# A change to a kernel

A Trainium2 kernel in raw Bass. Each change is traced through the code before it is run; then its result is given, and at the end why.

## The inputs

From the reference program:

~~~python
D_MODEL = 1024
BATCH = 1
SEQ = 512
DEPTH = 2
HEAD_DIM = 64
N_ATTN_HEADS = 8
ATTN_WIDTH = N_ATTN_HEADS * HEAD_DIM
DILATED_PATTERNS = ((128, 1), (512, 4), (2048, 16))
ROPE_THETA = 10000.0
NEG_INF = -1e30
N_DELTA_HEADS = 4
DELTA_DK = 128
DELTA_DV = 128
DELTA_K_WIDTH = N_DELTA_HEADS * DELTA_DK
DELTA_V_WIDTH = N_DELTA_HEADS * DELTA_DV
DELTA_CONV = 4
DELTA_CHUNK = 64
MIX_WIDTH = ATTN_WIDTH + DELTA_V_WIDTH
IN_COLS = 3 * ATTN_WIDTH + 2 * DELTA_K_WIDTH + 2 * DELTA_V_WIDTH + 2 * N_DELTA_HEADS
D_FF = 2816
FFN_CONV = 3
EPS = 1e-6
CHUNK = 64
POOL_WIDTH = D_MODEL // 2
POOL_WINDOWS = (2, 4, 8, 16)
N_POOL_GROUPS = len(POOL_WINDOWS)
POOL_GROUP = POOL_WIDTH // N_POOL_GROUPS
ATTN_WIDTH_2 = D_MODEL - POOL_WIDTH
N_HEADS = ATTN_WIDTH_2 // HEAD_DIM
ROPE_DIM = HEAD_DIM // 4
ROPE_THETA_2 = 500000.0
IDX_HEADS = 8
IDX_DIM = 64
IDX_ROPE_DIM = IDX_DIM // 4
TOPK_MAX = 256
Q_BLOCK = 64
D_FF_2 = 4 * D_MODEL
IN_WIDTH = sum(SPLITS)
def setup_inputs(seed=0):
    out = dict(first_inputs(seed))
    for name, value in second_inputs(seed + 1).items():
        if name != "x":
            out[name + "_2"] = value
    return out
def setup_inputs(seed=0):
    import zlib
    import numpy as np
    out = dict(_drawn_inputs(seed))
    spreads = {}
    factors = {'ffn_conv_b': 3.306,
     'g_pre_mix_2': 3.429,
     'pool_scale_2': 4.934,
     'g_post_mix_2': 4.716,
     'g_pre_ffn_2': 4.478,
     'g_post_ffn_2': 5.022}
    for name, (base, spread) in spreads.items():
        noise = np.random.default_rng([zlib.crc32(name.encode()), seed]).standard_normal(out[name].shape)
        drawn = base * np.exp(spread * noise) if base else spread * noise
        out[name] = __import__('jax').numpy.asarray(drawn.astype(out[name].dtype))
    for name, factor in factors.items():
        out[name] = (out[name] * factor).astype(out[name].dtype)
    return out
~~~

## The kernel

This version passes the check below. Parts that the changes do not touch are left out, as marked.

~~~python
from contextlib import ExitStack
import math
import numpy as np
import concourse.bass as bass
from concourse import mybir
F32 = mybir.dt.float32
F32R = mybir.dt.float32r
I32 = mybir.dt.int32
ALU = mybir.AluOpType
ACT = mybir.ActivationFunctionType
AX_X = mybir.AxisListType.X
P = 128
S = 512
D = 1024
KD = D // P
NT = S // P
LAYERS = 2
EPS = 1e-6
NEG = -1e30
REMOVED = -3e38
H1 = 8
HD = 64
HN = 4
CH = 64
NCH = S // CH
FF1 = 2816
NJ = FF1 // P
DCONV, FCONV = 4, 3
TOPK = 128
FF2 = 4096
# ... lines 31 to 41 stand in the diff
N_H1, N_ATT1, N_DN1, N_HF1, N_HID1 = 0, 8, 12, 16, 24
N_H2, N_PD2, N_PY2, N_ATT2, N_HF2, N_HID2 = 0, 8, 12, 16, 20, 28
PIECES = (24 + NJ, 28 + NH2)
N_HF = (N_HF1, N_HF2)
N_MIX = (16, 20)
SLOTS = 2 * 4 * NT + 3
PRE = 23
ATT_SPLIT = (14, 25)
def mixer_order():
    def spread(steps, n0, n1):
        out, n = [], n0
        for i, step in enumerate(steps):
            while n < n1 and (n - n0) * len(steps) <= i * (n1 - n0):
                out.append(("att", n, 0))
                n += 1
            out.append(step)
        return out + [("att", m, 0) for m in range(n, n1)]
    scans = [[("scan", c, j) for c in range(4 * pair, 4 * pair + 4) for j in range(3)] for pair in range(2)]
    second = []
    for k in range(PRE):
        second += [("pre", 1, k)] + scans[0][k - 1:k] * (1 <= k <= 12)
    first = [("small", 0, 0)] + [("pre", 0, k) for k in range(PRE)]
    return (spread(first, 0, ATT_SPLIT[0]) + spread(second, *ATT_SPLIT) + spread(scans[1], ATT_SPLIT[1], SLOTS))
ORDER = mixer_order()
EVENT_OF = {}
for _kind, _a, _k in ORDER:
    if _kind == "small":
        EVENT_OF["small"] = len(EVENT_OF)
    elif _kind == "pre":
        for _t in (2 * _a, 2 * _a + 1):
            EVENT_OF["pre", _t, _k] = len(EVENT_OF)
    elif _kind == "scan":
        EVENT_OF["scan", _a, _k] = len(EVENT_OF)
EVENTS = len(EVENT_OF)
def ev_pre(t, k):
    return EVENT_OF["pre", t, k]
def ev_scan(c, j):
    return EVENT_OF["scan", c, j]
IX_AT, _y = {}, 0
for _u, _n in ((6, 3), (7, 6), (8, 6), (9, 6), (10, 6), (11, 5)):
    IX_AT[_u] = tuple(range(_y, _y + _n))
    _y += _n
assert _y == 32
TOP_AT, _r = {}, 0
for _u, _n in ((9, 1), (10, 1), (11, 1), (12, 1), (13, 1), (14, 2), (15, 2), (16, 2), (17, 2), (18, 2), (19, 1)):
# ... lines 87 to 93 stand in the diff
         ("cos1", S), ("sin1", S), ("count", S), ("turn1", P), ("turn2", P),
         ("upto", P), ("even", 1), ("odd", 1), ("causal", P), ("level", 6 * P), ("icnt", 16)]
CAT, _o = {}, 0
for _n, _w in CONST:
    CAT[_n] = (_o, _w)
    _o += _w
CONST_W = _o
CONST_FIRST = CAT["cos1"][0]
PAR1 = [("pre", 8), ("post", 8), ("preff", 8), ("postff", 8), ("dconv", 12 * DCONV), ("dnorm", 1),
        ("alog", 4), ("dt", 4), ("fconv", 2 * NJ * FCONV), ("fbias", 2 * NJ), ("gates", KD * 8)]
PAR2 = [("pre", 8), ("post", 8), ("preff", 8), ("postff", 8), ("pscale", 4), ("gates", KD * 8)]
def offsets(table):
    at, o = {}, 0
    for n, w in table:
        at[n] = (o, w)
        o += w
    return at, o
PA1, PAR1_W = offsets(PAR1)
PA2, PAR2_W = offsets(PAR2)
PAR_W = max(PAR1_W, PAR2_W)
def constants():
    c = np.zeros((P, CONST_W), np.float32)
    def put(name, v):
        o, w = CAT[name]
        c[:, o:o + w] = v
    p = np.arange(P)
    inv = (1.0 / (np.float32(10000.0) ** (np.arange(0, HD, 2, dtype=np.float32) / np.float32(HD)))).astype(np.float32)
    ang = inv[(p % 64) % 32][:, None] * np.arange(S, dtype=np.float32)[None]
    put("cos1", np.cos(ang))
    put("sin1", np.sin(ang))
    dist = p[:, None] - (np.arange(S)[None] - (S - P))
    count = ((dist >= 0) & (dist <= 128)).astype(np.float64) + ((dist >= 0) & (dist % 4 == 0)) + ((dist >= 0) & (dist % 16 == 0))
    put("count", np.where(count > 0, np.log(np.maximum(count, 1)), NEG))
    for name, half, rot in (("turn1", 32, 64), ("turn2", 8, 16)):
        m = np.zeros((P, P), np.float32)
# ... lines 129 to 135 left out
    put("ident", np.eye(P))
# ... lines 137 to 142 left out
    put("causal", np.where(same & (j <= i), 0.0, NEG))
    put("level", np.concatenate([(i // (2 * b) == j // (2 * b)) & (i // b % 2 == 1) & (j // b % 2 == 0)
                                 for b in (1, 2, 4, 8, 16, 32)], axis=1))
    put("icnt", 1.0 / np.arange(1, 17, dtype=np.float32))
    f = (np.float32(500000.0) ** (-np.arange(8, dtype=np.float32) / np.float32(8))).astype(np.float32)
    put("invf", np.where(p % 64 < 16, f[p % 8], 0.0)[:, None])
# ... lines 149 to 155 left out
        self.sem = ctx.enter_context(nc.semaphore(name))
        self.per, self.credit = per, credit
    def at(self, w, k):
        return self.credit + (LAYERS * self.per[0] if w.b else 0) + w.L * self.per[w.b] + k
# ... lines 160 to 162 left out
def build(nc, d):
    ctx = ExitStack()
    with ctx:
        def sb(name, shape, dt, c=ctx):
            return c.enter_context(nc.sbuf_tensor(name, shape, dt))
        def signal(name, first, second, credit=0):
            return Signal(ctx, nc, name, (first, second), credit)
# ... lines 170 to 218 left out
        with ExitStack() as share:
# ... lines 220 to 228 left out
            pdH = sb("pdH", [P, 4, S], F32R, share)
            pdL = sb("pdL", [P, 4, S], F32R, share)
# ... lines 231 to 240 left out
        ACC = bank[0:2]
# ... lines 242 to 244 left out
        PT, OA, TRO = bank[5:8]
        def cst(name, a=0, b=None):
            o, n = CAT[name]
            return const[:, o + a:o + (n if b is None else b)]
# ... lines 249 to 253 left out
        loaded = [signal(f"loaded{s}", 16 * U1 // 2, 16 * U2 // 2) for s in range(2)]
        w_hi = signal("w_hi", U1, U2, 2)
        w_lo = signal("w_lo", U1, U2, 2)
        unit_done = signal("unit_done", U1, U2, 2)
# ... lines 258 to 287 left out
        pv_done = signal("pv_done", 32, 32)
        oa_read = signal("oa_read", 32, 32)
        tro_done = signal("tro_done", 16, 16)
        conv_in = signal("conv_in", 12, 0)
        dn_act = signal("dn_act", 12, 0)
        l2_copied = signal("l2_copied", 8, 0)
        l2_rstd = signal("l2_rstd", 2, 0)
        l2_done = signal("l2_done", 2, 0)
        dn_root = signal("dn_root", 1, 0)
        dn_inv = signal("dn_inv", 1, 0)
        dn_rstd = signal("dn_rstd", 4, 0)
        z_ready = signal("z_ready", 4, 0)
        gate_a = signal("gate_a", 1, 0)
        gate_b = signal("gate_b", 1, 0)
        g_ready = signal("g_ready", 1, 0)
        kd_in = signal("kd_in", 1, 0)
        kd_out = signal("kd_out", 1, 0)
        state_zero = signal("state_zero", 1, 0)
        d_done = signal("d_done", EVENTS, 0)
        d_free = [signal(f"d_free{b}", len(range(b, EVENTS, 3)), 0) for b in range(3)]
        gr_exp = signal("gr_exp", 4, 0)
        e_in = signal("e_in", 4, 0)
        e_ready = signal("e_ready", 4, 0)
        qdec_ready = signal("qdec_ready", 4, 0)
        xt_ready = signal("xt_ready", 4, 0)
        lt_ready = signal("lt_ready", 20, 0)
        glu_in = signal("glu_in", 2 * NJ, 0)
        gelu_done = signal("gelu_done", NJ, 0)
# ... lines 316 to 321 stand in the diff
        x_in = [ctx.enter_context(nc.semaphore(f"x_in{q}")) for q in range(4)]
        pos_in = ctx.enter_context(nc.semaphore("pos_in"))
        rope_sin_in = ctx.enter_context(nc.semaphore("rope_sin_in"))
        rope_ready = ctx.enter_context(nc.semaphore("rope_ready"))
        stored = ctx.enter_context(nc.semaphore("stored"))
        def heads(ap):
            return ap.rearrange("p (h c) -> p h c", c=P)
        def state_of(c):
            return sq[:, 0, :].rearrange("p (h c) -> p h c", c=P) if c % 2 else state[:, :, :]
        def per_head(ap, n=P):
            return ap.unsqueeze(2).broadcast_to([P, HN, n])
        def over_heads(ap, h=HN):
            return ap.unsqueeze(1).broadcast_to([P, h, ap.shape[-1]])
        def gcol(a, b=None):
            return gv[:, a:a + 16 if b is None else b]
        BA, XA, AX, E1, EBV, SP_, BETA, G_, SM, KDI, KD_, EG, GLB, BG, EA = (
            0, 32, 48, 64, 80, 96, 112, 128, 144, 208, 224, 240, 256, 288, 304)
        def tile4(a, t):
            return gv[:, a + 4 * t:a + 4 * t + 4]
        ATT = ((qT1, kT1, v1, sc1, pt1, ao1, st1, 0, N_ATT1), (qT2, kT2, v2, sc2, pt2, ao2, st2, 4, N_ATT2))
        MX, NMX, SUM, RS = 0, 4, 8, 12
        def bias_of(b, i):
            if b == 0:
                return cst("count", S - P * (i + 1), S)
            o = P * (i * (i + 1) // 2)
            return bias2[:, o:o + P * (i + 1)]
        def att_step(n):
# ... lines 349 to 366 left out
        DSTAT = bank[3:7]
# ... lines 368 to 380 left out
        def _(sp):
# ... lines 382 to 386 left out
            for s in range(2):
                load(Where(0, 0), d["w0"][s], 0, s)
# ... lines 389 to 391 left out
            with sp.Fori(1, U1 // 2) as i:
                for s in range(2):
                    load(Where(0, 0), d["w0"][i * 2 + s], i, s)
# ... lines 395 to 400 left out
            for s in range(2):
                load(Where(1, LAYERS), d["w1"][s], 0, s)
# ... lines 403 to 410 left out
        def _(pool):
            for ring in (w_lo, piece_lo):
                pool.nop().then_inc(ring.sem, ring.credit)
            def w_low(w, i2, s):
                pool.wait_ge(w_hi.sem, w_hi.at(w, 2 * i2 + s + 1))
                pool.wait_ge(unit_done.sem, unit_done.at(w, 2 * i2 + s - 1))
                pool.tensor_tensor(wL[:, s, :], raw[:, s, :], wH[:, s, :].bitcast(F32),
                                   ALU.subtract).then_inc(w_lo.sem, 1)
            def next_low(w, i2, s):
                w_low(w, i2 + 1, s)
# ... lines 421 to 443 left out
            with pool.Fori(0, LAYERS) as L:
# ... lines 445 to 447 left out
                for u in range(28):
                    if u == 1:
                        pool.wait_ge(const_rest, 16)
                    next_low(w, u // 2, u % 2)
# ... lines 452 to 466 left out
                with pool.Fori(0, 4) as i:
                    for s in range(2):
                        next_low(w, 14 + i, s)
                residual_odd(w, 0)
                norm_pieces(w, N_HF1)
                with pool.Fori(0, NJ // 2) as i:
                    for q in range(2):
                        for s in range(2):
                            next_low(w, 18 + i * 2 + q, s)
                        piece_low(w, N_HID1 + i * 2 + q, q, hidL1[:, bass.ds(i * 2 + q, 1), :],
                                  hidH1[:, bass.ds(i * 2 + q, 1), :])
                with pool.Fori(0, 12) as i:
                    for s in range(2):
                        next_low(w, 40 + i, s)
                residual_odd(w, 1)
            with pool.Fori(0, LAYERS) as L:
                w = Where(1, L)
                layer_params(w)
                norm_pieces(w, N_H2)
                for u in range(21):
                    next_low(w, u // 2, u % 2)
                    j = turn_of(1, u)
                    if j is not None and j < N_ROT[1]:
                        pool.wait_ge(acc_free[u % 2].sem, acc_free[u % 2].at(w, u // 2 + 1))
                        pool.wait_ge(turn_done.sem, turn_done.at(w, j - 1))
                        pool.tensor_tensor(pt2[:, j % 2, :], turn_src(1, j), rope2[:, 0, :],
                                           ALU.mult).then_inc(cos_done.sem, 1)
                    if 0 < u - POOL_U <= 4:
# ... lines 495 to 520 stand in the diff
            for ring in (w_hi, unit_done, *acc_free, sq_used, sc_read, turn_done, ix_used):
                act.nop().then_inc(ring.sem, ring.credit)
            def w_high(w, i2, s):
                act.wait_ge(loaded[s].sem, loaded[s].at(w, 16 * (i2 + 1)))
                act.wait_ge(unit_done.sem, unit_done.at(w, 2 * i2 + s - 1))
                act.activation(wH[:, s, :], raw[:, s, :], ACT.Copy).then_inc(w_hi.sem, 1)
            def next_high(w, i2, s):
                w_high(w, i2 + 1, s)
            def use_table(name):
                act.preload_act_table_set(name)
            def unit_wait(w, i2, s):
                act.wait_ge(unit_done.sem, unit_done.at(w, 2 * i2 + s + 1))
            def piece_high(w, n, s, dst, shape=lambda ap: ap):
                act.wait_ge(piece_ready.sem, piece_ready.at(w, n + 1))
                act.activation(dst, shape(piece[:, s, :]), ACT.Copy).then_inc(piece_hi.sem, 1)
            def square(w, r, s, src):
                act.wait_ge(sq_used.sem, sq_used.at(w, r - 1))
                act.activation(sq[:, s, :], src, ACT.Square).then_inc(sq_ready.sem, 1)
            def output_root(w, half):
                act.wait_ge(out_summed.sem, out_summed.at(w, half + 1))
                act.activation(root[:, 0, 0:NT], TRO[:, 0:NT], ACT.Sqrt, bias=cst("eps"),
                               scale=1.0 / D).then_inc(root_ready.sem, 1)
                use_table("natural_log")
            def norm(w, r0, half, n0, x0):
                for k in range(KD):
                    act.wait_ge(x_ready[k % 2].sem, x_ready[k % 2].at(w, x0 // 2 + k // 2 + 1))
                    square(w, r0 + k, k % 2, x[:, k, :])
                if half == 0:
# ... lines 549 to 563 left out
            def turn_input(w, j, i2, s, bank_i, a2, scale):
                unit_wait(w, i2, s)
# ... lines 566 to 586 left out
            def out_unit(w, i, s, j2, r, a2, bank_i):
                unit_wait(w, j2, s)
                square(w, r, s, ACC[bank_i][:, :])
                act.activation(MT[w.b][:, bass.ds(i, 1), :], ACC[bank_i][:, :], ACT.Copy)
                act.drain().then_inc(acc_free[bank_i].sem, 1)
                next_high(w, j2, s)
# ... lines 593 to 609 left out
            for q in range(4):
                act.wait_ge(x_in[q], 16)
                for m in range(2):
                    act.nop().then_inc(x_ready[m].sem, 1)
            with act.Fori(0, LAYERS) as L:
                w = Where(0, L)
                norm(w, 0, 0, N_H1, -KD)
                for u in range(28):
# ... lines 618 to 621 left out
                    elif u < 24:
# ... lines 623 to 625 left out
                        unit_wait(w, u // 2, u % 2)
                        act.activation(xconv(c), ACC[u % 2][:, :], ACT.Copy,
                                       scale=prm(w, "dconv", 4 * c + 3, 4 * c + 4)).then_inc(conv_in.sem, 1)
                    else:
                        unit_wait(w, u // 2, u % 2)
                        act.activation(zT[:, u - 24, :], ACC[u % 2][:, :], ACT.Copy).then_inc(acc_free[u % 2].sem, 1)
                    next_high(w, u // 2, u % 2)
# ... lines 633 to 701 left out
                with act.Fori(0, 4) as i:
                    for s in range(2):
                        out_unit(w, i * 2 + s, s, i + 14, i * 2 + 20 + s, i + 14, s)
# ... lines 705 to 707 left out
                with act.Fori(0, NJ // 2) as i:
                    for q in range(2):
                        i2 = i * 2 + q + 18
                        for s in range(2):
                            unit_wait(w, i2, s)
# ... lines 713 to 715 left out
                            next_high(w, i2, s)
# ... lines 717 to 722 left out
                with act.Fori(0, 4) as i:
                    for m in range(2):
                        for u in range(2):
                            y = 3 * m + u
                            next_high(w, i * 3 + 40 + y // 2, y % 2)
                        y = 3 * m + 2
                        unit_wait(w, i * 3 + 40 + y // 2, y % 2)
                        square(w, i * 2 + 36 + m, m, ACC[m][:, :])
                        act.activation(mT1[:, bass.ds(i * 2 + m, 1), :], ACC[m][:, :], ACT.Copy)
                        act.drain().then_inc(acc_free[m].sem, 1)
                        next_high(w, i * 3 + 40 + y // 2, y % 2)
                output_root(w, 1)
            with act.Fori(0, LAYERS) as L:
                w = Where(1, L)
                norm(w, 0, 0, N_H2, -KD)
                for u in range(21):
                    for y in IX_AT.get(u, ()):
                        wd = P * (y // 8 + 1)
                        act.wait_ge(ix_done.sem, ix_done.at(w, y + 1))
                        act.wait_ge(ix_used.sem, ix_used.at(w, y - 1))
                        act.activation(ir[:, y % 2, 0:wd], (PT, OA)[y % 2][:, 0:wd], ACT.Relu,
                                       scale=HD ** -0.5).then_inc(ix_relu.sem, 1)
                    j = turn_of(1, u)
                    if j is not None:
                        turn_input(w, j, u // 2, u % 2, u % 2, u // 2, HD ** -0.5 if 5 <= j < 9 else 1.0)
                    else:
                        g = u - POOL_U
                        unit_wait(w, u // 2, u % 2)
                        if g >= 2:
                            act.wait_ge(piece_ready.sem, piece_ready.at(w, N_PD2 + g - 1))
                        act.activation(pu[:, g % 2, :], ACC[u % 2][:, :], ACT.Copy).then_inc(acc_free[u % 2].sem, 1)
                    next_high(w, u // 2, u % 2)
                    if 0 < u - POOL_U <= 4:
# ... lines 756 to 794 stand in the diff
            def new_piece(w, n):
                dve.wait_ge(piece_lo.sem, piece_lo.at(w, n - 1))
            def norm(w, half, n0, name):
                if half == 0:
                    dve.wait_ge(par_in.sem, par_in.at(w, 1))
                dve.wait_ge(rstd_ready.sem, rstd_ready.at(w, half + 1))
                for k in range(KD):
                    new_piece(w, n0 + k)
                    dve.scalar_tensor_tensor(piece[:, k % 2, :], x[:, k, :], prm(w, name, k, k + 1),
                                             rstd[:, :], ALU.mult, ALU.mult).then_inc(piece_ready.sem, 1)
            def sum_output(w, k, r0, of_bank=None):
                dve.memset(SQ_SUM[w.b][:, :], 0.0)
                dve.drain()
                with dve.Fori(0, KD // 2) as i:
                    for m in range(2):
                        if of_bank:
                            of_bank(i, m)
                        dve.wait_ge(sq_ready.sem, sq_ready.at(w, i * 2 + r0 + m + 1))
                        dve.tensor_tensor(SQ_SUM[w.b][:, :], SQ_SUM[w.b][:, :], sq[:, m, :], ALU.add).then_inc(sq_used.sem, 1)
                        dve.drain()
                dve.drain().then_inc(sq_summed.sem, 1)
            def copy_gates(w):
                dve.wait_ge(gates_raw.sem, gates_raw.at(w, 1))
                dve.tensor_copy(gates_place(w.b), TRO[0:8, :]).then_inc(gates_copied.sem, 1)
            def residual(w, half, name):
                m = MT[w.b]
                dve.wait_ge(root_ready.sem, root_ready.at(w, half + 1))
                dve.reciprocal(root[:, 1, 0:NT], root[:, 0, 0:NT]).then_inc(root_inv.sem, 1)
# ... lines 823 to 878 left out
            def convolve(w, c):
                u = c + 12
                dve.wait_ge(conv_in.sem, conv_in.at(w, c + 1))
                for lag in (1, 2, 3):
                    last = dve.scalar_tensor_tensor(xconv(c)[:, lag:S], ACC[u % 2][:, 0:S - lag],
# ... lines 884 to 924 left out
            def delta_pre(w, t, k):
                e = ev_pre(t, k)
                psum, free = heads(DB[e % 3][:, :]), d_free[e % 3].sem
                E, A, X, XT = (r[t % 2][:, :, :] for r in (eb, ab, xb, xtb))
# ... lines 929 to 1008 left out
            with dve.Fori(0, LAYERS) as L:
# ... lines 1010 to 1051 left out
                with dve.Fori(0, NJ // 2) as i:
                    for q in range(2):
                        for s in range(2):
                            buf = mT1[:, 2 * q + s, :]
                            dve.wait_ge(glu_in.sem, glu_in.at(w, i * 4 + 2 * q + s + 1))
                            for lag in (1, 2):
                                last = dve.scalar_tensor_tensor(
# ... lines 1059 to 1087 left out
            def top_round(rounds):
# ... lines 1089 to 1094 left out
                for i in [i for i, r in rounds if r == TOPK // 8 - 1]:
# ... lines 1096 to 1105 left out
            def pool_window(w, g):
# ... lines 1107 to 1111 left out
                    lag, dst = 1 << step, sc2[:, step % 2, :]
                    dve.tensor_tensor(dst[:, lag:S], src[:, lag:S], src[:, 0:S - lag], ALU.add)
                    dve.tensor_copy(dst[:, 0:lag], src[:, 0:lag])
                    dve.drain()
                    src = dst
                other = sc2[:, (g + 1) % 2, 0:win]
                dve.tensor_tensor(other, src[:, 0:win], cst("icnt", 0, win), ALU.mult)
                new_piece(w, N_PD2 + g)
                dve.scalar_tensor_tensor(piece[:, g % 2, :], src, 1.0 / win, u, ALU.mult, ALU.subtract)
                dve.drain()
                dve.tensor_tensor(piece[:, g % 2, 0:win], other, u[:, 0:win], ALU.subtract)
                dve.drain().then_inc(piece_ready.sem, 1)
            with dve.Fori(0, LAYERS) as L:
                w = Where(1, L)
                norm(w, 0, N_H2, "pre")
                dve.wait_ge(rope_ready, 1)
                for u in range(21):
                    if u == 0:
                        copy_gates(w)
                    if u == 2:
                        gate_scale(w)
                    for n, y in enumerate(IX_AT.get(u + 1, ())):
                        index_score(w, y)
                    j = turn_of(1, u)
                    if j is not None:
                        turn_finish(w, j)
                    else:
                        pool_window(w, u - POOL_U)
# ... lines 1140 to 1147 stand in the diff
                    dve.drain().then_inc(piece_ready.sem, 1)
                for n in range(SLOTS):
                    attention(w, n)
                    if n in TOP_STEPS:
                        top_round(TOP_STEPS[n])
                sum_output(w, 0, 8)
                residual(w, 0, "post")
                norm(w, 1, N_HF2, "preff")
                for c in range(FCHUNKS):
                    with dve.Fori(0, HCH // 2) as i:
                        for s in range(2):
                            bk = (33 + s) % 2
                            dve.wait_ge(acc_free[bk].sem, acc_free[bk].at(w, i + 12 * c + 16 + s + 1))
                            new_piece(w, i * 2 + N_HID2 + HCH * c + s)
                            dve.tensor_tensor(piece[:, s, :], relu[:, s, :], relu[:, s, :],
# ... lines 1163 to 1169 stand in the diff
                residual(w, 1, "postff")
        @block.tensor
        def _(pe):
            pe.wait_ge(const_in, 16)
            ident = cst("ident")
            def unit(w, i2, s, bk, a2, tiles, rhs_hi, rhs_lo, first=True, last=True, pieces=None, w0=0, done=True,
                     between=(), whole=(0, 0)):
                pe.wait_ge(w_lo.sem, w_lo.at(w, 2 * i2 + s + 1))
                if first:
                    pe.wait_ge(acc_free[bk].sem, acc_free[bk].at(w, a2))
                for k in range(tiles):
                    if pieces is not None:
                        n = whole[1] if whole[0] <= k < whole[1] else k + 1
                        pe.wait_ge(piece_lo.sem, piece_lo.at(w, pieces + n))
                    c = (w0 + k) * P
                    for j, (wt, rhs) in enumerate(((wH, rhs_hi(k)), (wL, rhs_hi(k)), (wH, rhs_lo(k)))):
                        mm = pe.matmul(ACC[bk][:, :], wt[:, s, c:c + P], rhs, start=first and k == 0 and j == 0,
                                       stop=last and k == tiles - 1 and j == 2)
# ... lines 1188 to 1195 stand in the diff
                return hL[:, k, :]
            def token_sums(out, squares, **group):
                for t in range(NT):
                    mm = pe.matmul(out(t), squares[:, t * P:t * P + P], cst("ones", 0, 1), **group)
                return mm
            def norm_sum(w, r0):
                for k in range(KD):
                    pe.wait_ge(sq_ready.sem, sq_ready.at(w, r0 + k + 1))
                    pe.matmul(STAT[:, :], cst("ones"), sq[:, k % 2, :], start=k == 0,
                              stop=k == KD - 1).then_inc(sq_used.sem, 1)
            def output_sum(w, half):
                pe.wait_ge(sq_summed.sem, sq_summed.at(w, half + 1))
                token_sums(lambda t: TRO[:, t:t + 1], SQ_SUM[w.b], start=True, stop=True).then_inc(out_summed.sem, 1)
                pe.wait_ge(root_inv.sem, root_inv.at(w, half + 1))
                for t in range(NT):
                    mm = pe.matmul(PT[:, t * P:t * P + P], root[:, 1, t:t + 1].broadcast_to([P, P]), ident,
                                   start=True, stop=True)
                mm.then_inc(spread.sem, 1)
            def l2_sum(w, c):
                if c == 0:
                    pe.wait_ge(stat_free.sem, stat_free.at(w, 1))
                else:
                    pe.wait_ge(l2_copied.sem, l2_copied.at(w, c))
                pe.wait_ge(sq_ready.sem, sq_ready.at(w, 8 + c + 1))
                pe.matmul(STAT[:, :], cst("ones"), sq[:, c % 2, :], start=True, stop=True).then_inc(sq_used.sem, 1)
            def index_logits(w, y):
                i, h = y // 8, y % 8
                if y == 0:
# ... lines 1224 to 1240 left out
            def narrow(w):
                pe.wait_ge(gw_lo.sem, gw_lo.at(w, 1))
                for k in range(KD):
                    for j, (a, g) in enumerate(((hH, gwH), (hH, gwL), (hL, gwH))):
                        mm = pe.matmul(TRO[0:8, :], g[:, k * 8:k * 8 + 8], a[:, k, :],
                                       start=k == 0 and j == 0, stop=k == KD - 1 and j == 2)
                mm.then_inc(gates_raw.sem, 1)
# ... lines 1248 to 1251 left out
            def attention(w, n):
# ... lines 1253 to 1271 left out
                if 0 <= m < 32:
# ... lines 1273 to 1276 left out
                    for j in range(i + 1):
                        mm = pe.matmul(OA[:, 0:HD], pt[:, m % 2, j * P:j * P + P],
                                       v[:, j, (2 * f + h) * HD:(2 * f + h) * HD + HD], start=j == 0, stop=j == i)
                    mm.then_inc(pv_done.sem, 1)
# ... lines 1281 to 1294 left out
            def delta_small(w):
# ... lines 1296 to 1301 left out
                for i, name in enumerate(("even", "odd")):
                    pe.matmul(out[i * CH:i * CH + CH, 16:32], cst(name).broadcast_to([P, CH]), gcol(G_, G_ + 16),
                              start=True, stop=True)
                    mm = pe.matmul(out[:, 32 + 16 * i:48 + 16 * i], cst(name).broadcast_to([P, P]),
                                   gcol(G_, G_ + 16), start=True, stop=True)
                mm.then_inc(d_done.sem, 1)
            def delta_pre(w, t, k):
# ... lines 1309 to 1316 left out
                LT, A, X, XT, M = (r[t % 2] for r in (eb, ab, xb, xtb, mb))
# ... lines 1318 to 1343 left out
                for h in range(HN):
                    o = out[:, h * P:h * P + P]
                    if h in two:
                        mm = pe.matmul(o, two[h][0], two[h][1], start=True, stop=True)
                    elif k == 4:
                        mm = pe.transpose(o, XT[:, h, :], ident)
                    else:
                        mm = pe.transpose(o, (dk if k == 19 else dv)[:, h, tc], ident)
                mm.then_inc(d_done.sem, 1)
            def delta_scan(w, c, j):
# ... lines 1354 to 1357 left out
                if j == 0:
# ... lines 1359 to 1362 left out
                    for h in range(HN):
                        mm = pe.matmul(out[p0:p0 + CH, h * P:h * P + P], dk[:, h, cc], old[:, h, :],
                                       start=True, stop=True)
                elif j == 1:
                    out = start(w, e, ev_scan(c, 0))
                    for h in range(HN):
                        mm = pe.matmul(out[:, h * P:h * P + P], kdec[p0:p0 + CH, t, h, :], vn[p0:p0 + CH, h, :],
                                       start=True, stop=True)
                else:
                    out = start(w, e)
                    pe.wait_ge(qdec_ready.sem, qdec_ready.at(w, t + 1))
                    for h in range(HN):
                        o = out[:, h * CH:h * CH + CH]
                        pe.matmul(o, old[:, h, :], dq[:, h, cc], start=True, stop=False)
                        mm = pe.matmul(o, vn[p0:p0 + CH, h, :], qkT[p0:p0 + CH, t, h, p0:p0 + CH],
                                       start=False, stop=True)
                mm.then_inc(d_done.sem, 1)
            with pe.Fori(0, LAYERS) as L:
                w = Where(0, L)
                norm_sum(w, 0)
                for u in range(28):
                    unit(w, u // 2, u % 2, u % 2, u // 2, KD, h_hi, h_lo, pieces=N_H1 if u == 0 else None)
# ... lines 1385 to 1413 left out
                for h in range(HN):
                    for t in range(NT):
                        mm = pe.matmul(DSTAT[h][:, t * P:t * P + P],
                                       root[:, 1, 4 * t + h:4 * t + h + 1].broadcast_to([P, P]), ident,
                                       start=True, stop=True)
                    mm.then_inc(dn_rstd.sem, 1)
                with pe.Fori(0, KD // 2) as i:
                    for s in range(2):
                        unit(w, i + 14, s, s, i + 14, KD, h_hi, h_lo, pieces=(N_ATT1, None)[s], whole=(0, 4))
                output_sum(w, 0)
                norm_sum(w, 28)
                with pe.Fori(0, NJ) as i:
                    for s in range(2):
                        unit(w, i + 18, s, s, i + 18, KD, h_hi, h_lo, pieces=(N_HF1, None)[s])
                with pe.Fori(0, KD // 2) as i:
                    for m in range(2):
                        for u in range(3):
                            y = 3 * m + u
                            unit(w, i * 3 + 40 + y // 2, y % 2, m, i + 40, min(8, NJ - 8 * u),
                                 lambda k, u=u: hidH1[:, 8 * u + k, :], lambda k, u=u: hidL1[:, 8 * u + k, :],
                                 first=u == 0, last=u == 2, pieces=N_HID1 + 8 * u if m == 0 else None)
                output_sum(w, 1)
            with pe.Fori(0, LAYERS) as L:
                w = Where(1, L)
                norm_sum(w, 0)
                for u in range(21):
                    unit(w, u // 2, u % 2, u % 2, u // 2, KD, h_hi, h_lo, pieces=N_H2 if u == 0 else None,
                         between=[lambda y=y: index_logits(w, y) for y in IX_AT.get(u, ())])
                    if u == 2:
                        pe.wait_ge(gates_copied.sem, gates_copied.at(w, 1))
                    if u and turn_of(1, u - 1) is not None:
                        turn(w, turn_of(1, u - 1))
                    if u == 0:
                        narrow(w)
                    if u == 2:
# ... lines 1449 to 1474 stand in the diff
                output_sum(w, 1)
def tiles(a):
    return a.reshape(a.shape[0] // P, P, a.shape[1]).transpose(1, 0, 2)
def unit_of(a):
    u = tiles(a).reshape(P, -1)
    return np.pad(u, ((0, 0), (0, KD * P - u.shape[1])))
def columns(a, order):
    return [unit_of(a[:, c * P:c * P + P]) for c in order]
def channel_cols(a):
    return a.reshape(-1, P).T
def kernel(**inputs):
    import concourse.bacc as bacc
    from concourse.bass_utils import run_bass_kernel_spmd
    z = {k: np.ascontiguousarray(v) for k, v in inputs.items()}
    interleave = [c for j in range(NJ) for c in (j, NJ + j)]
    w0, w1, par0, par1 = [], [], [], []
    for l in range(LAYERS):
        win = z["w_in"][l]
        w0 += columns(win, range(28)) + columns(z["w_out"][l], range(KD)) + columns(z["ffn_w_in"][l], interleave)
        down = z["ffn_w_out"][l]
        for m in range(KD):
            w0 += [unit_of(down[r * P:min(r + 8, NJ) * P, m * P:m * P + P]) for r in (0, 8, 16)]
        fconv = z["ffn_conv_w"][l].reshape(FCONV, 2 * NJ, P)[:, interleave]
        par0.append(np.concatenate([
            channel_cols(z["norm_pre_mix"][l]), channel_cols(z["norm_post_mix"][l]),
            channel_cols(z["norm_pre_ffn"][l]), channel_cols(z["norm_post_ffn"][l]),
            z["dn_conv_w"][l].reshape(DCONV, 12, P).transpose(2, 1, 0).reshape(P, -1),
            z["dn_norm_w"][l][:, None],
            np.broadcast_to(z["dn_a_log"][l], (P, 4)), np.broadcast_to(z["dn_dt_bias"][l], (P, 4)),
            fconv.transpose(2, 1, 0).reshape(P, -1),
            z["ffn_conv_b"][l].reshape(2 * NJ, P)[interleave].T,
            tiles(win[:, 28 * P:]).reshape(P, -1)], axis=1))
        win = z["w_in_2"][l]
        ik = win[:, 20 * P:20 * P + 64]
# ... lines 1509 to 1515 stand in the diff
            down = z["w_ff2_2"][l][HCH * P * c:HCH * P * (c + 1)]
            for m in range(KD):
                w1 += [unit_of(down[r * D:r * D + D, m * P:m * P + P]) for r in range(2)]
        par1.append(np.concatenate([
            channel_cols(z["g_pre_mix_2"][l]), channel_cols(z["g_post_mix_2"][l]),
            channel_cols(z["g_pre_ffn_2"][l]), channel_cols(z["g_post_ffn_2"][l]),
            channel_cols(z["pool_scale_2"][l]), tiles(win[:, 20 * P + 64:]).reshape(P, -1)], axis=1))
    arrays = {
        "x_dram": np.ascontiguousarray(tiles(z["x"][0].T)),
        "w0_dram": np.stack(w0), "w1_dram": np.stack(w1),
        "par_dram": np.stack([np.pad(p, ((0, 0), (0, PAR_W - p.shape[1]))) for p in (*par0, *par1, par1[-1])]),
        "pos_dram": z["positions_2"][0], "const_dram": constants(),
    }
    nc = bacc.Bacc("TRN2", target_bir_lowering=False, num_devices=1)
    d = {n[:-5]: nc.dram_tensor(n, a.shape, mybir.dt.from_np(a.dtype), kind="ExternalInput").ap()
         for n, a in arrays.items()}
    d["out"] = nc.dram_tensor("out_dram", (P, KD, S), F32, kind="ExternalOutput").ap()
    build(nc, d)
    r = run_bass_kernel_spmd(nc, [arrays], core_ids=[0])
    out = r.results[0]["out_dram"]
    return np.ascontiguousarray(out.transpose(1, 0, 2).reshape(D, S).T).reshape(1, S, D)
~~~

## The check

Each version is built for the chip and then run in the instruction-level simulator with its race detector on. The run must end, and the outputs must be finite and agree with the reference within bounds. A version can fail by a data race, a semaphore race, a deadlock, NaN or inf, wrong values, a read of memory that it has not written, or a refusal by the build. The simulator fills memory that was never written with NaN and refuses most reads of bytes that still belong to an earlier tile.

## Change 1, to the kernel above

~~~diff
--- before.py
+++ after.py
@@ -31,11 +31,11 @@
 NH2 = FF2 // P
 HCH = 16
 FCHUNKS = NH2 // HCH
-U_IN = (28, 24)
+U_IN = (28, 22)
 U_OUT = (8, 8)
 POOL_U = 5
 U1 = 28 + 8 + 2 * NJ + 3 * KD
-U2 = 24 + 8 + NH2 + 2 * KD * FCHUNKS
+U2 = 22 + 8 + NH2 + 2 * KD * FCHUNKS
 UNITS = (U1, U2)
 G_IN = (28, 25)
 GROUPS = (28 + 8 + 2 * NJ + KD, 25 + 8 + NH2 + KD * FCHUNKS)
@@ -87,7 +87,11 @@
     TOP_AT[_u] = [[(1, r), (2, r)] for r in range(_r, _r + _n)]
     _r += _n
 assert _r == TOPK // 8
-TOP_STEPS = {n: [(3, n - 1)] for n in range(1, TOPK // 8 + 1)}
+_r = 0
+for _u, _n in ((17, 1), (18, 0), (19, 1), (20, 3)):
+    TOP_AT.setdefault(_u, []).extend([(3, r)] for r in range(_r, _r + _n))
+    _r += _n
+TOP_STEPS = {2 * (r - _r) + 1: [(3, r)] for r in range(_r, TOPK // 8)}
 TWO_PI = (6.28125, 0.0019350051879882812, 2 * math.pi - 6.28125 - 0.0019350051879882812)
 PI_BELOW = 3.1415925
 CONST = [("ident", P), ("ones", P), ("invf", 1), ("eps", 1), ("one", 1), ("qscale", 1), ("halfpi", 1),
@@ -316,6 +320,7 @@
         ix_done = signal("ix_done", 0, 32)
         ix_relu = signal("ix_relu", 0, 32)
         ix_used = signal("ix_used", 0, 32, 2)
+        pool_done = signal("pool_done", 0, 4)
         cos_done = signal("cos_done", 0, 13)
         const_in = ctx.enter_context(nc.semaphore("const_in"))
         const_rest = ctx.enter_context(nc.semaphore("const_rest"))
@@ -495,26 +500,24 @@
                         g = u - POOL_U - 1
                         piece_low(w, N_PD2 + g, g % 2, pdL[:, g, :], pdH[:, g, :])
                 for g in range(4):
-                    if g != 1:
-                        u = (21, 21, 22, 23)[g]
-                        next_low(w, u // 2, u % 2)
                     piece_low(w, N_PY2 + g, g % 2, hL[:, g, :], hH[:, g, :])
+                next_low(w, 10, 1)
                 for f in range(4):
                     piece_low(w, N_ATT2 + f, f % 2, att_place(w, f, hL), att_place(w, f, hH), heads)
                 with pool.Fori(0, 4) as i:
                     for s in range(2):
-                        next_low(w, 12 + i, s)
+                        next_low(w, 11 + i, s)
                 residual_odd(w, 0)
                 norm_pieces(w, N_HF2)
                 for c in range(FCHUNKS):
                     with pool.Fori(0, HCH // 2) as i:
                         for s in range(2):
-                            next_low(w, 16 + 16 * c + i, s)
+                            next_low(w, 15 + 16 * c + i, s)
                             piece_low(w, N_HID2 + HCH * c + i * 2 + s, s, hidL2[:, bass.ds(i * 2 + s, 1), :],
                                       hidH2[:, bass.ds(i * 2 + s, 1), :])
                     with pool.Fori(0, KD) as i:
                         for s in range(2):
-                            next_low(w, 24 + 16 * c + i, s)
+                            next_low(w, 23 + 16 * c + i, s)
                 residual_odd(w, 1)
         @block.scalar
         def _(act):
@@ -756,39 +759,37 @@
                         g = u - POOL_U - 1
                         piece_high(w, N_PD2 + g, g % 2, pdH[:, g, :])
                 for g in range(4):
-                    if g != 1:
-                        u = (21, 21, 22, 23)[g]
-                        next_high(w, u // 2, u % 2)
                     piece_high(w, N_PY2 + g, g % 2, hH[:, g, :])
+                next_high(w, 10, 1)
                 use_table("exp_and_others")
                 for n in range(SLOTS):
                     attention(w, n)
                 use_table("sqrt_and_others")
                 with act.Fori(0, 4) as i:
                     for s in range(2):
-                        out_unit(w, i * 2 + s, s, i + 12, i * 2 + 8 + s, i + 12, (25 + s) % 2)
+                        out_unit(w, i * 2 + s, s, i + 11, i * 2 + 8 + s, i + 12, (25 + s) % 2)
                 output_root(w, 0)
                 norm(w, 16, 1, N_HF2, 0)
                 for c in range(FCHUNKS):
                     with act.Fori(0, HCH // 2) as i:
                         for s in range(2):
                             bk = (33 + s) % 2
-                            unit_wait(w, i + 16 + 16 * c, s)
+                            unit_wait(w, i + 15 + 16 * c, s)
                             act.activation(relu[:, s, :], ACC[bk][:, :], ACT.Relu).then_inc(acc_free[bk].sem, 1)
-                            next_high(w, i + 16 + 16 * c, s)
+                            next_high(w, i + 15 + 16 * c, s)
                             piece_high(w, N_HID2 + HCH * c + i * 2 + s, s, hidH2[:, bass.ds(i * 2 + s, 1), :])
                     with act.Fori(0, KD // 2) as i:
                         for m in range(2):
                             bk = (49 + m) % 2
-                            next_high(w, i * 2 + 24 + 16 * c + m, 0)
-                            unit_wait(w, i * 2 + 24 + 16 * c + m, 1)
+                            next_high(w, i * 2 + 23 + 16 * c + m, 0)
+                            unit_wait(w, i * 2 + 23 + 16 * c + m, 1)
                             if c == 0:
                                 act.activation(mT2[:, bass.ds(i * 2 + m, 1), :], ACC[bk][:, :],
                                                ACT.Copy).then_inc(acc_free[bk].sem, 1)
                             else:
                                 act.wait_ge(acc_free[bk].sem, acc_free[bk].at(w, i + 12 * c + 24 + m + 1))
                                 square(w, i * 2 + 24 + m, m, mT2[:, bass.ds(i * 2 + m, 1), :])
-                            next_high(w, i * 2 + 24 + 16 * c + m, 1)
+                            next_high(w, i * 2 + 23 + 16 * c + m, 1)
                 output_root(w, 1)
         @block.vector
         def _(dve):
@@ -1140,8 +1141,8 @@
                     for rounds in TOP_AT.get(u, ()):
                         top_round(rounds)
                 for g in range(4):
-                    u, a = (21, 21, 22, 23)[g], 21 + g
-                    dve.wait_ge(unit_done.sem, unit_done.at(w, u + 1))
+                    a = 21 + g
+                    dve.wait_ge(pool_done.sem, pool_done.at(w, g + 1))
                     new_piece(w, N_PY2 + g)
                     dve.tensor_scalar(piece[:, g % 2, :], ACC[a % 2][:, :], prm(w, "pscale", g, g + 1), None,
                                       ALU.mult).then_inc(acc_free[a % 2].sem, 1)
@@ -1163,7 +1164,7 @@
                                               ALU.mult).then_inc(piece_ready.sem, 1)
                 def add_chunk(i, m):
                     bk = (49 + m) % 2
-                    dve.wait_ge(unit_done.sem, unit_done.at(w, i * 4 + 48 + 32 * (FCHUNKS - 1) + 2 * m + 2))
+                    dve.wait_ge(unit_done.sem, unit_done.at(w, i * 4 + 46 + 32 * (FCHUNKS - 1) + 2 * m + 2))
                     dve.tensor_tensor(mT2[:, bass.ds(i * 2 + m, 1), :], mT2[:, bass.ds(i * 2 + m, 1), :],
                                       ACC[bk][:, :].unsqueeze(1), ALU.add).then_inc(acc_free[bk].sem, 1)
                 sum_output(w, 1, 24, add_chunk)
@@ -1188,8 +1189,9 @@
                     for n, small in enumerate(between):
                         if k == n + tiles - 1 - len(between):
                             small()
-                if done:
-                    mm.then_inc(unit_done.sem, 1)
+                if done is None:
+                    return mm
+                mm.then_inc(unit_done.sem, 1)
             def h_hi(k):
                 return hH[:, k, :]
             def h_lo(k):
@@ -1449,26 +1451,29 @@
                         narrow_turn(w)
                 turn(w, turn_of(1, 20))
                 for g in range(4):
-                    u, a = (21, 21, 22, 23)[g], 21 + g
-                    unit(w, u // 2, u % 2, a % 2, a // 2, 1, lambda k, g=g: pdH[:, g, :], lambda k, g=g: pdL[:, g, :],
-                         pieces=N_PD2 + g, w0=1 if g == 1 else 0, done=g > 0)
+                    a = 21 + g
+                    mm = unit(w, 10, 1, a % 2, a // 2, 1, lambda k, g=g: pdH[:, g, :], lambda k, g=g: pdL[:, g, :],
+                              pieces=N_PD2 + g, w0=g, done=None)
+                    mm.then_inc(pool_done.sem, 1)
+                pe.wait_ge(pool_done.sem, pool_done.at(w, 4))
+                pe.nop().then_inc(unit_done.sem, 1)
                 for n in range(SLOTS):
                     attention(w, n)
                 with pe.Fori(0, KD // 2) as i:
                     for s in range(2):
-                        unit(w, i + 12, s, (25 + s) % 2, i + 12 + s, KD, h_hi, h_lo, pieces=(N_PY2, None)[s],
+                        unit(w, i + 11, s, (25 + s) % 2, i + 12 + s, KD, h_hi, h_lo, pieces=(N_PY2, None)[s],
                              whole=(4, 8))
                 output_sum(w, 0)
                 norm_sum(w, 16)
                 for c in range(FCHUNKS):
                     with pe.Fori(0, HCH // 2) as i:
                         for s in range(2):
-                            unit(w, i + 16 + 16 * c, s, (33 + s) % 2, i + 12 * c + 16 + s, KD, h_hi, h_lo,
+                            unit(w, i + 15 + 16 * c, s, (33 + s) % 2, i + 12 * c + 16 + s, KD, h_hi, h_lo,
                                  pieces=(N_HF2, None)[s])
                     with pe.Fori(0, KD // 2) as i:
                         for m in range(2):
                             for s in range(2):
-                                unit(w, i * 2 + 24 + 16 * c + m, s, (49 + m) % 2, i + 12 * c + 24 + m, KD,
+                                unit(w, i * 2 + 23 + 16 * c + m, s, (49 + m) % 2, i + 12 * c + 24 + m, KD,
                                      lambda k, s=s: hidH2[:, 8 * s + k, :], lambda k, s=s: hidL2[:, 8 * s + k, :],
                                      first=s == 0, last=s == 1,
                                      pieces=N_HID2 + HCH * c + 8 * s if m == 0 else None)
@@ -1509,7 +1514,7 @@
         w1 += [unit_of(np.concatenate([ik, ik], axis=1))]
         w1 += columns(win, [*range(16, 20), *range(4), *range(4, 16)])
         wp = z["w_pool_2"][l]
-        w1 += [unit_of(np.concatenate([wp[0], wp[1]])), unit_of(wp[2]), unit_of(wp[3])]
+        w1 += [unit_of(wp.reshape(4 * P, P))]
         w1 += columns(z["w_out_2"][l], range(KD))
         for c in range(FCHUNKS):
             w1 += columns(z["w_ff1_2"][l], range(HCH * c, HCH * c + HCH))
~~~

### Trace

1. Hunks in order.
 - `U_IN` 24 to 22 and `U2`: per-layer weight-unit count, which sizes `loaded`, `w_hi`, `w_lo`, `unit_done`.
 - `TOP_AT` / `TOP_STEPS`: rounds `(3, r)` start in projection steps 17 to 20, the rest in odd attention slots.
 - New semaphore `pool_done`, 4 per second-phase layer.
 - Pool engine: one `next_low(w, 10, 1)` replaces three; later unit indices drop by 1.
 - Scalar: the same, with `out_unit`, `unit_wait`, `next_high` indices down by 1.
 - Vector: waits on `pool_done`; `add_chunk` constant 48 to 46.
 - PE `unit`: `done=None` returns the matmul; otherwise it always increments.
 - PE pooling: four groups from unit (10,1), then a wait and a nop; later indices down by 1.
 - Host: all pool weights in one unit.

2. Unit count. HCH = 16, NH2 = 32, FCHUNKS = 2. `U2` = 22 + 8 + 32 + 32 = 94, so 47 pairs. Host: 1 + 4 + 4 + 12 = 21 columns, 1 pool unit, 8 output units, 2 × (16 + 16) = 64. The sum is 94. Even parity keeps slot s = unit % 2 across layers. `GROUPS` keeps 25 groups, which matches 21 projections plus 4 pool groups.

3. Index ranges. Projections use units 0..20 and the pool unit is 21 = (10,1). Output: i + 11 gives pairs 11..14. FF up, c = 0: i + 15 gives 15..22; down: `i * 2 + 23 + m` gives 23..30. With c = 1: 31..38 and 39..46. Pair 46 is the last of 47. On Pool, `23 + 16 * c + i` for i in 0..7 gives the same 23..30 and 39..46. Scalar has `i * 2 + 23 + 16 * c + m`, the same. `add_chunk` first trip: 46 + 32 + 0 + 2 = 80; the second chunk's first down pair is 39, units 78 and 79, so 80 units done is exact. Last trip i = 3, m = 1: 12 + 78 + 2 + 2 = 94. Exact.

4. Are the next-unit conversions each made once? In the loop, u = 20 prepares unit 22, `w_low(w, 11, 0)`. Then `next_low(w, 10, 1)` prepares unit 23. The output loop's first trip prepares unit 24. No gap and no duplicate; Scalar has the same sequence. The last call prepares pair 47, which is pair 0 of the next layer, or the extra load at `Where(1, LAYERS)`. The printed sp lines show part of that load; its loop bounds for w1 are left out.

5. Are the pool weights addressed correctly? `unit_of(wp.reshape(4 * P, P))` gives column block k = rows of `wp[k]`, width 512 padded to 1024. PE reads `c = (w0 + k) * P` with w0 = g, k = 0, thus `wp[g]`. The reshape needs four 128×128 groups: POOL_GROUP = 512 / 4 = 128. Correct.

6. PE pooling by hand. Each g waits `w_lo.at(w, 22)`, the low part of unit 21, made by `next_low(w, 9, 1)` at u = 19. Banks and thresholds: a = 21,22,23,24 gives banks 1,0,1,0 and a2 = 10,11,11,12. The loop before leaves 11 groups in bank 0 and 10 in bank 1. So g = 0 needs 10 releases in bank 1, g = 1 needs 11 in bank 0, g = 2 needs the release of g = 0, g = 3 that of g = 1. Vector releases `acc_free[a % 2]` per group. The pieces wait is `N_PD2 + g + 1`, as before.

7. Can slot 1 be overwritten while group 3 still uses it? `w_high(w, 11, 1)` and `w_low(w, 11, 1)` wait `unit_done.at(w, 22)`. Unit 20 supplies count 21. Count 22 comes from `pe.nop().then_inc(unit_done.sem, 1)`. The Trainium skill (PSUM, engine vs sequencer instructions) warns that a trailing nop's increment is no completion signal. Here `pe.wait_ge(pool_done.sem, pool_done.at(w, 4))` stands before it, and `pool_done` is attached to the matmuls. The fourth increment means the last pool matmul completed, so the nop cannot signal early. Closed by that wait.

8. Could two increments of `unit_done` meet one wait? Unit 20's increment is on its last matmul. The Trainium skill (TensorE) states that matmuls complete in program order, so it precedes `pool_done`'s fourth increment and hence the nop. Unit 22's increment is on a matmul queued after the nop. Values 21, 22, 23 have one source each. `pool_done` has one incrementing engine, and its layer base L × 4 agrees with four increments.

9. Removed ordering on the vector side. Formerly group 0 was read only after `unit_done` 22, which group 1 raised. Now it is read after `pool_done` 1, the increment on group 0's own matmul, while PE may write group 1 in the other bank. No shared bank. Scalar then overwrites `hH[:, 0, :]` through `piece_high(w, N_PY2 + g, ...)`. Did units 0..20, which read `hH`, finish? The piece depends on `pool_done` 1, whose matmul follows all of them in program order, and completion is in that order. Group matmuls read `pdH`, `pdL`, not `hH`.

10. Is there a cycle? Scalar takes all four pieces before `next_high(w, 10, 1)`. The pieces need Vector, which needs `pool_done` and `piece_lo`. Pool handles four `piece_low` before its `next_low`. PE's four groups need only unit 21, `acc_free` and the PD pieces, none of which comes after those calls. Unit 23 is needed only after attention. No cycle.

11. `done` semantics: `if done is None: return mm`, else increment. The old `done=g > 0` was the only printed use with a false value and is gone. Left-out PE lines might call `unit` with it, but nothing printed shows that. For pooling, `between` is empty, so `mm` is the group's last matmul, j = 2.

12. Top-k rounds. u = 17 adds (3,0); u = 18 adds none; u = 19 adds (3,1); u = 20 adds (3,2),(3,3),(3,4). Then `_r` = 5, and r = 5..15 fall in slots 1,3,...,21. All 16 rounds occur once and in order. Each entry is a list of pairs, as `top_round` unpacks.

13. Are block 3's scores complete at u = 17? They are y = 24..31. `IX_AT[11]` ends at 31 and Vector runs `index_score` for `IX_AT.get(u + 1)`, so they finish at u = 10. Whether block 3's rounds share scratch with blocks 1 and 2 (rounds to u = 19) or with turn buffers is in left-out lines. The calls are sequential on Vector.

14. Is block 3's bias ready in time? Formerly it finished after slot 16, now after slot 21. `att_step` is left out. With 32 steps, 8 heads per token block and block-major order, block 3 starts at step 24. A head-major order would use block 3 long before slot 16, which the old schedule could not serve. Slot 21 lies before 24.

15. Output units: `out_unit(..., i + 11, ...)` waits units 22 + 2i + s, the ones PE runs as `i + 11`. Group indices `i + 12` and banks (25 + s) % 2 stay, since the group count is unchanged.

16. Weighing. The unit counts, slots, banks and waits close. The riskiest new access is the rewrite of `wH` / `wL` slot 1 behind the nop's increment, closed by `pe.wait_ge(pool_done.sem, pool_done.at(w, 4))`. The remaining doubt is the left-out top-k scratch and slot order, which could give wrong values. A pass is forecast.

Verdict before the run: it passes the check (chance of passing: 87 in 100).

### Result

The version passed the check.

## Why change 1 passed

A near version deadlocked:

~~~text
DeadlockException: Deadlock detected!
simulate(): machine quiescent with 6 timeline(s) still parked — deadlock:
  Core 0: ACT waits for PE, PE waits for PL, PL waits for ACT.
  The program has branches, so an instruction said to be still to come may never run.
  Core 0: ACT is stuck at I-12069 (FusedRegOps, just before kernel.py:541): unit_done (Sem104) is 234 and must be >= 235. PE I-9885 (Matmult, kernel.py:1187) adds 1 on each pass of its loop, and PE is stuck in that loop at I-12197; 35 more instructions would add to it.
[cut]
~~~

From that version to this one:

~~~diff
--- before.py
+++ after.py
@@ -768,5 +768,5 @@
                 with act.Fori(0, 4) as i:
                     for s in range(2):
-                        out_unit(w, i * 2 + s, s, i + 12, i * 2 + 8 + s, i + 12, (25 + s) % 2)
+                        out_unit(w, i * 2 + s, s, i + 11, i * 2 + 8 + s, i + 12, (25 + s) % 2)
                 output_root(w, 0)
                 norm(w, 16, 1, N_HF2, 0)
~~~

The change removes two weight units from every second-phase layer, so every later pair index must drop by one on PE, Pool and Scalar together. The easiest break is an engine left behind. Scalar's `out_unit(w, i * 2 + s, s, i + 11, ...)` keeps the output loop aligned with PE's `unit(w, i + 11, s, ...)` and Pool's `next_low(w, 11 + i, s)`.

The near version kept `i + 12` in that line. Its first trip waits `unit_done.at(w, 25)`, which unit 24 raises. In layer 0 that is 2 + 2 × 104 + 25 = 235, the value in the message. PE had finished units 0 to 23, giving 210 + 24 = 234. Unit 24 first waits for `w_lo`; Pool makes that part only after `w_hi`; Scalar's next increment of `w_hi`, the 25th of the layer, which Pool needs for unit 24, comes only after the wait, in `next_high` (there called as `next_high(w, 12, 0)`, which by its index is meant for unit 26). That is the printed cycle: ACT waits for PE, PE for PL, PL for ACT. With `i + 11` the first wait is for unit 22, count 23, and `next_high(w, 11, 0)` then prepares unit 24. The rule comes from the code, and the message confirms the numbers.

The reused slot is guarded separately: `pe.wait_ge(pool_done.sem, pool_done.at(w, 4))` precedes the nop that raises `unit_done`. A version without that wait was not run.

The trace in hindsight. The forecast was right. Steps 3, 4 and 15 decided it: output pairs 11..14, preparation of units 22, 23 and 24 in turn, and `out_unit(..., i + 11, ...)` matched to PE. Step 7 closed the separate risk of the nop. Step 14 guessed the attention order, since `att_step` is left out, and step 13 left the top-k scratch open. The pass settles both for the simulator's check, as it does the left-out calls of step 11 and the load bounds of step 4; it settles nothing about a chip. Step 10 found no cycle around the pool groups but did not trace the output loop; the index match of step 15 covers the cycle that the near version hit.

To carry over. When a change removes units from a ring shared by several engines, recompute on each engine the first unit it waits for and the unit it prepares next. A wait for a unit whose preparation follows that wait on the same queue is a deadlock.
